# A change to a kernel

A Trainium2 kernel in raw Bass. Each change is traced through the code before it is run; then its result is given, and at the end why.

## The inputs

From the reference program:

~~~python
D_MODEL = 1024
BATCH = 1
SEQ = 256
DEPTH = 2
DEC_BATCH = 8
DEC_SEQ = 4
PAST_LEN = 2048
PAGE_SIZE = 128
D_A = D_MODEL
NA_BLOCKS = 16
CONV_W = 4
LRU_C = 8.0
H_B = 8
HD_B = D_MODEL // H_B
D_B = H_B * HD_B
ROT_DIM = HD_B // 4
ROPE_THETA = 500000.0
DILATIONS = ((128, 1), (512, 4), (2048, 16))
MAX_WINDOW = 2048
QBLOCK = 128
D_C = 2 * D_MODEL
NH_C = 4
DH_C = D_C // NH_C
QKV_BLOCK = 4
MLSTM_CHUNK = 64
D_FF = 4 * D_MODEL
N_EVEN = (DEPTH + 1) // 2
N_ODD = DEPTH // 2
EPS = 1e-6
F32 = jnp.float32
kernel_name = 'hawk_longnet_mlstm_hybrid_step'
~~~

The reference program's inputs, by name, type and shape:

~~~text
x_prompt: float32 [1, 256, 1024]
x_sample: float32 [8, 4, 1024]
state_rglru_conv: float32 [1, 8, 3, 1024]
state_rglru_h: float32 [1, 8, 1024]
cache_swa_k: float32 [1, 8, 2048, 8, 128]
cache_swa_v: float32 [1, 8, 2048, 8, 128]
state_mlstm_conv: float32 [1, 8, 3, 2048]
state_mlstm_C: float32 [1, 8, 4, 512, 512]
state_mlstm_n: float32 [1, 8, 4, 512]
state_mlstm_m: float32 [1, 8, 4]
norm_mix_pre: float32 [2, 1024]
norm_mix_post: float32 [2, 1024]
norm_ffn_pre: float32 [2, 1024]
norm_ffn_post: float32 [2, 1024]
w_ffn_up: float32 [2, 1024, 4096]
w_ffn_down: float32 [2, 4096, 1024]
w_in_ab: float32 [1, 1024, 5120]
conv_a_w: float32 [1, 4, 1024]
conv_a_b: float32 [1, 1024]
lru_wa: float32 [1, 16, 64, 64]
lru_ba: float32 [1, 1024]
lru_wx: float32 [1, 16, 64, 64]
lru_bx: float32 [1, 1024]
lru_lambda: float32 [1, 1024]
w_out_ab: float32 [1, 2048, 1024]
w_in_c: float32 [1, 1024, 4096]
conv_c_w: float32 [1, 4, 2048]
conv_c_b: float32 [1, 2048]
mlstm_wq: float32 [1, 512, 4, 4]
mlstm_wk: float32 [1, 512, 4, 4]
mlstm_wv: float32 [1, 512, 4, 4]
mlstm_w_gate: float32 [1, 6144, 8]
mlstm_b_gate: float32 [1, 8]
mlstm_norm: float32 [1, 2048]
mlstm_skip: float32 [1, 2048]
w_out_c: float32 [1, 2048, 1024]
~~~

## The kernel

This version passes the check below. Parts that the changes do not touch are left out, as marked.

~~~python
from contextlib import ExitStack
import numpy as np
import concourse.bass as bass
from concourse import mybir
F32 = mybir.dt.float32
F32R = mybir.dt.float32r
ALU = mybir.AluOpType
ACT = mybir.ActivationFunctionType
AX = mybir.AxisListType
P = 128
D = 1024
SEQ = 256
# ... lines 13 to 15 left out
T = SEQ + NS
# ... lines 17 to 23 left out
MT = D // P
H = 8
# ... lines 26 to 31 left out
NBLK = 16
DC = 2 * D
CT = DC // P
NH = 4
DH = DC // NH
ET = DH // P
QB = 4
FF = 4 * D
NEG = -1e30
KEYS = [p for p in range(PAST) if p >= PAST - DIL[1][0] or p % DIL[2][1] < NT]
NK = len(KEYS)
KT = NK // P
NKS = NK + NS
KV_SLOTS = 8
HALF_B = NB // 2
# ... lines 47 to 52 stand in the diff
DENSE = [(D, 5 * D), (2 * D, D), (D, FF), (FF, D), (D, 4 * D), (2 * D, D), (D, FF), (FF, D)]
IN_AB, OUT_AB, UP0, DOWN0, IN_C, OUT_C, UP1, DOWN1 = range(8)
UK = 8
UM = 4
W_SLOTS = 8
G_PARTS = 22
GAP = 12
OPEN, BEHIND = 3, 8
UNITS = [k // (UK * P) * (m // (UM * P)) for k, m in DENSE]
STEP0 = [UM * sum(UNITS[:i]) for i in range(8)]
OUT0 = [sum(m // P for _, m in DENSE[:i]) for i in range(8)]
NUNITS = sum(UNITS)
NSTEPS = UM * NUNITS
TILE = UK * P
PARTS = [("g_mix_pre", 2 * MT), ("g_mix_post", 2 * MT), ("g_ffn_pre", 2 * MT), ("g_ffn_post", 2 * MT),
# ... lines 68 to 85 left out
assert ITEMS % 2 == 0
# ... lines 87 to 106 left out
def program(nc, A, O):
    ctx = ExitStack()
    with ctx:
# ... lines 110 to 112 left out
        def at(name, off, *dims, dt=F32, parts=P):
            off = (off + 31) // 32 * 32
            n = int(np.prod(dims))
            assert off + 4 * n <= ARENA, (name, off + 4 * n - ARENA)
            t = nc.alloc_sbuf_tensor_at(name, [parts, n], dt, offset=arena0 + off)[:, :]
            if len(dims) == 2:
                t = t.rearrange("p (a b) -> p a b", b=dims[1])
            if len(dims) == 3:
                t = t.rearrange("p (a b c) -> p a b c", b=dims[1], c=dims[2])
            return t, (off + 4 * n + 31) // 32 * 32
# ... lines 123 to 127 left out
        w_raw, o = at("w_raw", o, W_SLOTS, TILE)
        w_lo, _ = at("w_lo", w_raw_at, W_SLOTS, TILE, dt=F32R)
# ... lines 130 to 146 left out
        xin_lo, behind_xin = at("xin_lo", o, MT, T, dt=F32R)
        hid_hi, o = at("hid_hi", behind_xin, FF // P, T, dt=F32R)
# ... lines 149 to 151 left out
        xa, o = at("xa", behind_xin, MT, ROW)
        behind_ga = o + 4 * MT * T
        v_at = o + 3 * 4 * MT * T
        gaqkv, o = at("gaqkv", o, 4 * MT, T)
        ga, q, k, v = (gaqkv[:, MT * i:MT * i + MT] for i in range(4))
        ya_hi, ya_end = at("ya_hi", o, MT, T, dt=F32R)
        ya_lo, ya_end = at("ya_lo", ya_end, MT, T, dt=F32R)
        HM = MT // 2
        xc, o = at("xc", o, HM, ROW)
        rp, o = at("rp", o, HM, ROW)
        tp, o = at("tp", o, HM, ROW)
        ip, o = at("ip", o, HM, ROW)
        assert ya_end <= o
# ... lines 165 to 167 left out
        assert kv_end <= w_parts_end
        amask, amask_end = at("amask", kv_end, 3 * P)
        assert amask_end <= w_parts_end
        kv_w = [at(f"kv_w{i}", w_raw_at + 4 * TILE * HALF_B * i, HALF_B, NK)[0] for i in range(len(IN_W))]
        kv = [t[:, i] for t in (kv_a, kv_b, *kv_w) for i in range(HALF_B)]
        cosr, o = at("cosr", o, T, parts=ROT)
        sinr, o = at("sinr", o, T, parts=ROT)
        rotm, o = at("rotm", o, ROT, parts=ROT)
        qz_a, o = at("qz_a", o, HALF_B, H * (32 + NT))
        qz = [qz_a[:, i] for i in range(HALF_B)]
        qz_of = [t[:, 0:H * 32].rearrange("p (h c) -> p h c", c=32) for t in qz]
        qz_diag = [t.rearrange("p (h c) -> p h c", c=32 + NT)[:, :, 0:NT] for t in qz]
        att, o = at("att", o, 2, 8)
        pack_a, o = at("pack_a", o, MT, (1 + NB) * CW)
        lruw_at = o
        lruw, o = at("lruw", o, 2 * MT, P)
        lrut, o = at("lrut", o, 8, MT)
        smask_at = o
        smask, o = at("smask", o, NK + 2 * NS)
# ... lines 187 to 198 stand in the diff
        pvs, o = at("pvs", smask_at, D)
        pS = [at("pS_0", rot_at, 3 * P)[0], at("pS_1", o, 3 * P)[0]]
        pTp = [at("pTp_0", o + 4 * 3 * P, 3 * P)[0], at("pTp_1", ya_end, 3 * P)[0]]
        assert o + 2 * 4 * 3 * P <= rot_at and ya_end + 4 * 3 * P <= kv_at
        xm, o = at("xm", behind_xin, CT, ROW)
        behind_xm = o
        z, o = at("z", o, CT, T)
        y1_hi, _ = at("y1_hi", behind_xm, CT, T, dt=F32R)
        y1_lo, _ = at("y1_lo", behind_xin, CT, T, dt=F32R)
        xms, o = at("xms", o, CT, NS)
        qkvw, o = at("qkvw", o, 3, CT, QB)
        bmask, o = at("bmask", o, P)
        hs4, fold_at = at("hs4", o, DH)
        hs_junk, fold_at = at("hs_junk", fold_at, DH, parts=NS)
        fold, o = at("fold", o, 2 * CT, NS)
# ... lines 214 to 242 left out
        assert o <= work + 4 * 3 * CT * (2 * NH + P)
# ... lines 244 to 254 left out
        assert o <= convt_end
# ... lines 256 to 258 left out
        assert o <= behind_xin
        bc, o = at("bc", rstd_at, 2, NBC)
        qn, o = at("qn", o, ET, NS)
        assert o <= phase
        slot = 4 * HD2 * DH
        slots_at = ([spare_at + slot * i for i in range(C_EARLY)] + [spare_at - 2 * slot, spare_at - slot, w_hi_at - slot]
                    + [phase + slot * i for i in range(3)])
# ... lines 266 to 271 left out
        assert o <= slots_at[6]
# ... lines 273 to 282 left out
        def samples(row_ap, lo, n):
            if len(row_ap.shape) == 2:
                return row_ap[:, S0:ROW].rearrange("p (b c) -> p b c", c=LONG)[:, :, lo:lo + n]
            return row_ap[:, :, S0:ROW].rearrange("p m (b c) -> p m b c", c=LONG)[:, :, :, lo:lo + n]
# ... lines 287 to 307 left out
        raw_in = [sem(f"raw_in{s}") for s in range(W_SLOTS)]
# ... lines 309 to 339 left out
        ya_hi_ready = sem("ya_hi_ready")
        ya_ready = sem("ya_ready")
# ... lines 342 to 354 left out
        yb_hi_ready = sem("yb_hi_ready")
        yb_ready = sem("yb_ready")
# ... lines 357 to 414 left out
        y1s_hi = sem("y1s_hi")
        y1s_ready = sem("y1s_ready")
        y1_full = sem("y1_full")
        y1_hi_ready = sem("y1_hi_ready")
        y1_ready = sem("y1_ready")
        block = ctx.enter_context(nc.Block())
        def loop(eng, n, body, peel_first=True, peel_last=False):
            a, b = (1 if peel_first else 0), (n - 1 if peel_last else n)
            if peel_first:
                body(0)
            if b - a > 1:
                with eng.Fori(a, b) as i:
                    body(i)
            elif b > a:
                body(a)
# ... lines 430 to 436 stand in the diff
            by_dve = USES[u % len(USES)] in DVE_READS
            n = sum(1 for j in range(u + 1) if (USES[j % len(USES)] in DVE_READS) == by_dve)
            return (stage_read_v if by_dve else stage_read_a), n
        def quad_slots(n):
            c = next(c for c in range(len(BY_SLOT)) if n in BY_SLOT[c])
            return range(HALF_B * c, HALF_B * c + HALF_B), kv_in[c], BY_SLOT[c].index(n) + 1
        def ab_use(name):
            return AB_USES.index(name)
        def ab_reads(u):
            by_act = AB_USES[u][0] in "ri"
            reads_of = [4 if name[1] == "0" and name[0] in "qk" else 1 for name in AB_USES]
            n = sum(reads_of[j] for j in range(u + 1) if (AB_USES[j][0] in "ri") == by_act)
            return (ab_read_a if by_act else ab_read_v), n
        def ab_fills(u):
            return sum(4 if name in ("q0", "k0") else 1 for name in AB_USES[:u + 1])
# ... lines 452 to 468 left out
        def _(sp):
# ... lines 470 to 472 left out
            def weight_rounds(a, b):
                with sp.Fori(a, b) as i:
                    for s in range(W_SLOTS):
                        sp.wait_ge(step_done, W_SLOTS * i + s - W_SLOTS + 1)
                        weights(W_SLOTS * i + s, s)
            def cache_quad(n):
                slots, full, nth = quad_slots(n)
                for b4, s in enumerate(slots):
                    if n in IN_W:
                        sp.wait_ge(step_done, STEP0[OUT_AB] - W_SLOTS + UM * (IN_W.index(n) + 1))
                    elif nth > 1:
                        sp.wait_ge(kv_free, HALF_B * max(m for c in BY_SLOT if n in c for m in c if m < n) + b4 + 1)
                    sp.dma_start(kv[s], A["kv"][HALF_B * n + b4]).then_inc(full, 16)
            sp.dma_start(x, A["x"]).then_inc(x_in, 16)
            for s in range(W_SLOTS):
                weights(s, s)
            cache_quad(0)
            cache_quad(1)
            for g in range(W_SLOTS, STEP0[OUT_AB]):
                sp.wait_ge(step_done, g - W_SLOTS + 1)
                weights(g, g % W_SLOTS)
                if g - W_SLOTS + 1 in K_AT:
                    cache_quad(K_AT.index(g - W_SLOTS + 1) + 2)
            for n in (15, 18, 16, 17, 19):
                cache_quad(n)
            def weights_over(slot):
                sp.wait_ge(kv_free, HALF_B * (BY_SLOT[2 + slot // UM][-1] + 1))
# ... lines 500 to 508 stand in the diff
            sp.wait_ge(ropep_done, 8)
            sp.dma_start(O["k"], k.rearrange("p h t -> p (h t)")).then_inc(kv_stored, 16)
            sp.wait_ge(scanned, 2)
            store_cols(sp, O["pack_a"], pack_a.rearrange("p m c -> p (m c)"))
            weight_rounds(STEP0[OUT_AB] // W_SLOTS + 1, STEP0[IN_C] // W_SLOTS + 1)
            sp.wait_ge(step_done, STEP0[IN_C])
            sp.wait_ge(x_new, 2 * MT)
            for dst, name in ((qkvw, "qkvw"), (wgate, "wgate"), (bmask, "bmask"), (sel, "sel"), (tri, "tri"), (stri, "stri"),
                              (four_eyes, "four_eyes"), (gsel, "gsel"), (sel3, "sel3"), (gsml, "gsml")):
                sp.dma_start(dst, A[name]).then_inc(consts_c_in, 16)
            def c_load(i):
                h, r = divmod(i, ITEMS)
                b, half = ORDER[r]
                s = i % C_SLOTS
                if b < NB:
# ... lines 524 to 537 left out
            weight_rounds(STEP0[IN_C] // W_SLOTS + 1, STEP0[OUT_C] // W_SLOTS)
# ... lines 539 to 563 left out
            weight_rounds(STEP0[OUT_C] // W_SLOTS + 1, NSTEPS // W_SLOTS)
# ... lines 565 to 572 left out
        def _(act):
            order = Tally(act, a_order)
            def act_hi(l, it, base):
                g = base + 8 * it + l
                if not (isinstance(g, int) and g < UM):
                    act.wait_ge(step_done, g - UM + 1)
                act.wait_ge(raw_in[l % W_SLOTS], 16 * (base // W_SLOTS + it + l // W_SLOTS + 1))
                act.activation(w_hi[:, l % UM], w_raw[:, l % W_SLOTS], ACT.Copy).then_inc(hi_ready, 1)
            def steps(ph, groups, evac):
                base = STEP0[ph]
                def body(it):
                    for l in range(8 * groups):
                        here = isinstance(it, int)
                        ahead = ph == OUT_AB and here and it == 0 and l + 2 < UM
                        if not (ahead or here and base + 8 * groups * it + l + 2 in STOPS):
                            act_hi(l + 2, groups * it, base)
                        if here and base + 8 * groups * it + l + 1 in (STEP0[UP0], STEP0[IN_C], STEP0[UP1]):
                            act_hi(l + 3, groups * it, base)
# ... lines 591 to 603 left out
            def norm_in(s, n, gain, layer, between=None, ph=None):
                if ph:
                    act_hi(OPEN, 0, STEP0[ph])
                for m in range(MT):
                    if n:
                        act.wait_ge(x_new, MT * (n - 1) + m + 1)
                    act.activation(xin_hi[:, m], x[:, m], ACT.Copy, scale=pcol(gain, layer * MT + m)
# ... lines 611 to 614 left out
                for g in range(OPEN + 1, BEHIND if ph else 0):
                    act_hi(g, 0, STEP0[ph])
                stat_std(s)
            def block_out(ph, s, per, gain, layer):
                groups = max(1, per // 2)
                def evac(it, l):
# ... lines 621 to 628 left out
                    act.activation(y[:, m], out, ACT.Copy, scale=pcol(gain, layer * MT + m)
# ... lines 630 to 632 left out
            def mlp_up(ph, n):
                def evac(it, l):
# ... lines 635 to 640 left out
                    act.activation(hid_hi[:, bass.ds(m, 1)].rearrange("p a t -> p (a t)"), relu2[:, l % 2], ACT.Copy
# ... lines 642 to 645 left out
                def body(it):
                    for l in range(8):
# ... lines 648 to 650 left out
                        act_hi(l + 3, it, base)
# ... lines 652 to 659 left out
            for m in range(MT):
                act.activation(xin_hi[:, m], x[:, m], ACT.Copy, scale=pcol("g_mix_pre", m)).then_inc(xin_hi_ready, 1)
            act_hi(0, 0, 0)
            act_hi(1, 0, 0)
            stat_squares(0, lambda m: x[:, m], lambda m: None)
            act_hi(2, 0, 0)
            act_hi(3, 0, 0)
# ... lines 667 to 673 left out
            def gates(g, m):
                c = m // HM
                if c and m % HM == 0:
# ... lines 677 to 679 left out
                act.activation((rp, ip)[g][:, m % HM, PAD:ROW], ps[:, 6 + ab_use(name) % 2, 0:CONV], ACT.Sigmoid,
                               bias=pcol(("lru_ba", "lru_bx")[g], m)).then_inc(ab_read_a, 1)
            def decays(c):
# ... lines 683 to 685 left out
                act.wait_ge(*ab_reads(ab_use(f"i{HM * c + HM - 1}")))
                for m in range(HM):
                    order.mark(act.activation(tp[:, m, PAD:ROW], rp[:, m, PAD:ROW], ACT.Tanh,
                                              scale=lrut[:, 7, c * HM + m:c * HM + m + 1]))
                order.wait()
                for m in range(HM):
                    last = act.activation(rp[:, m, PAD:ROW], rp[:, m, PAD:ROW], ACT.Exp,
                                          scale=lrut[:, 6, c * HM + m:c * HM + m + 1])
# ... lines 694 to 697 left out
            def branch_gelu(c):
                act.wait_ge(out_taken, 24 + HM * (c + 1))
                own = ga[:, c * HM:c * HM + HM]
# ... lines 701 to 704 left out
            for g in range(STEP0[OUT_AB]):
                if 2 <= g < STEP0[OUT_AB] - 2:
                    act_hi(g + 2, 0, 0)
# ... lines 708 to 722 left out
                if 35 <= g < 39:
                    for m in range(2):
                        gates((g - 35) // 2, HM + 2 * ((g - 35) % 2) + m)
                if g == 38:
                    decays(1)
            def probabilities(f):
                for i in range(2):
                    act.wait_ge(spt_ready, 2 * f + i + 1)
                    if i == 0:
                        act.activation(pT[:, 0:4, P * f:P * f + P], ps[:, 0, :].rearrange("p (k r) -> p k r", k=4),
                                       ACT.Copy).then_inc(spt_taken, 1)
                    else:
                        act.activation(pT[:, 4:7, P * f:P * f + P],
                                       ps[:, 1, 0:3 * P].rearrange("p (k r) -> p k r", k=3), ACT.Copy
                                       ).then_inc(spt_taken, 1)
                        act.activation(pT[0:NS, 7, P * f:P * f + P], ps[0:NS, 1, 3 * P:4 * P], ACT.Copy
                                       ).then_inc(spt_taken, 1)
            def values_turned(r):
# ... lines 741 to 743 left out
                act.activation(vtok[0:n, tt, 512 * half:512 * half + 512], ps[0:n, VT_BANKS[r], :], ACT.Copy
# ... lines 745 to 748 left out
            def sample_sums(f):
                act.wait_ge(own_pv, 2 * (f + 1))
                if f:
                    act.wait_ge(syb_ready, f)
                act.activation(pvs.rearrange("p (a b) -> p a b", a=2), ps[:, 2 - 2 * f:4 - 2 * f, :], ACT.Copy
                               ).then_inc(spv_taken, 1)
            def sample_out(f):
                act.wait_ge(syb_ready, f + 1)
                c0 = SEQ + NS // 2 * f
                act.activation(yb_hi[:, :, c0:c0 + NS // 2], ps[:, 2 + 2 * f, 0:P].rearrange("p (h t) -> p h t", h=H),
                               ACT.Copy).then_inc(ybs_hi_ready, 1)
# ... lines 760 to 766 left out
            def prompt_turned(h):
# ... lines 768 to 770 left out
                act.activation(pTp[h % 2], ps[:, 6, 0:3 * P], ACT.Copy).then_inc(pt_taken, 1)
            def prompt_out(h):
# ... lines 773 to 775 left out
                if h == 0:
                    act.activation(first_out, out, ACT.Copy).then_inc(first_copied, 1)
                    act.wait_ge(first_copied, 1)
                    out = first_out
                act.activation(yb_hi[:, h, 0:SEQ], out, ACT.Copy).then_inc(yb_hi_ready, 1)
            prompt_exp(0)
            values_turned(4)
            values_turned(5)
            sample_exp(1)
            prompt_exp(1)
            input_roots(1)
            prompt_turned(0)
            prompt_out(0)
            act.wait_ge(scanned, 2)
            prompt_turned(1)
# ... lines 791 to 810 stand in the diff
            norm_in(2, 1, "g_ffn_pre", 0, ph=UP0)
            mlp_up(UP0, 0)
            block_out(DOWN0, 3, 4, "g_ffn_post", 0)
            norm_in(4, 2, "g_mix_pre", 1, ph=IN_C)
            def conv_first(m):
                if m >= 4:
                    act.wait_ge(xcc_ready, m - 3)
                act.activation(convt[:, m % 4, 0:CONV], xm[:, m, PAD:ROW], ACT.Identity,
                               scale=pcol("conv_c_w", (CW - 1) * CT + m), bias=pcol("conv_c_b", m)
                               ).then_inc(conv0_ready, 1)
            def conv_silu(m):
                act.wait_ge(convc_ready, m + 1)
                c = convt[:, m % 4, 0:CONV]
                act.activation(xcc[:, m, 0:SEQ], c[:, 0:SEQ], ACT.Silu)
                act.activation(seqs(xcc[:, m, SEQ:T]),
                               c[:, SEQ:SEQ + NB * LONG].rearrange("p (b c) -> p b c", c=LONG)[:, :, PAD:LONG],
                               ACT.Silu).then_inc(xcc_ready, 1)
            def row_samples(m):
                act.activation(seqs(xms[:, m]), samples(xm[:, m], PAD, NT), ACT.Copy).then_inc(xms_ready, 1)
            def gate_parts():
                act.wait_ge(gparts_ready, 4)
                act.activation(gparts, ps[:, 4, 0:T], ACT.Copy).then_inc(gparts_copied, 1)
# ... lines 833 to 851 left out
            for g in range(UM * UNITS[IN_C]):
                if g + 2 >= BEHIND and base + g + 2 not in STOPS:
                    act_hi(g + 2, 0, base)
# ... lines 855 to 872 left out
            def qk(h):
                for e in range(ET):
                    act.activation(qf[:, e], staged(h, f"q{e}")[:, 0:T], ACT.Copy).then_inc(stage_read_a, 1)
                for e in range(ET):
                    act.activation(kf[:, e], staged(h, f"k{e}")[:, 0:T], ACT.Copy, scale=DH ** -0.5
                                   ).then_inc(stage_read_a, 1)
            def keys_by_token(h):
                for tt in range(2):
                    act.activation(ktok[:, tt], staged(h, f"kt{tt}"), ACT.Copy, scale=DH ** -0.5
                                   ).then_inc(stage_read_a, 1)
            act.wait_ge(gcol_ready, 1)
            act.activation(tokg.rearrange("p a b -> p (a b)"), ps[:, 5, 0:4 * NH], ACT.Copy)
            act.activation(tokg_s.rearrange("p a b -> p (a b)"), ps[0:NS, 5, 4 * NH:6 * NH], ACT.Copy)
            act.activation(w3, ps[0:3 * NS, 5, 6 * NH:7 * NH], ACT.Copy, scale=DH ** -0.5)
            act.activation(seln, sel3[:, 1], ACT.Copy).then_inc(gcol_taken, 1)
# ... lines 888 to 890 left out
            def own_keys(h):
                act.activation(kst[:, h % 2], staged(h, "ks")[0:3 * NS], ACT.Copy, scale=w3[:, h:h + 1]
                               ).then_inc(kst_hi_ready, 1)
            def values_by_token(h):
                for tt in range(2):
                    src = staged(h, f"vt{tt}")
                    act.activation(vtk[:, tt], src, ACT.Copy)
                    act.activation(vw[:, tt], src, ACT.Copy, scale=tokg[:, tt, NH + h:NH + h + 1]
                                   ).then_inc(stage_read_a, 1)
                src = staged(h, "vs")
                act.activation(vtk_s, src[0:NS], ACT.Copy)
                act.activation(vst[:, h % 2], src[0:3 * NS], ACT.Copy).then_inc(vst_hi_ready, 1)
            def head_rows(h):
                act.activation(bc[:, h % 2, 0:512], staged(h, "bc0"), ACT.Copy).then_inc(stage_read_a, 1)
                act.activation(bc[:, h % 2, 512:NBC], staged(h, "bc1")[:, 0:NBC - 512], ACT.Copy
# ... lines 906 to 912 left out
            def own_values(h, b):
                n = NB * h + b
                act.wait_ge(stage_read_v, reads(use(h, "vs"))[1])
                if n >= 2:
                    ho, bo = divmod(n - 2, NB)
                    act.wait_ge(c_mm, item(ho, bo, 1) + 1)
                act.activation(vb[:, n % 2], vst[:, h % 2], ACT.Copy, scale=sel3[:, 0, b:b + 1]).then_inc(vb_ready, 1)
# ... lines 920 to 923 left out
            def prompt_state(h, half):
# ... lines 925 to 929 left out
                act.activation(cring[s], ps[:, banks_of(i):banks_of(i) + HD2, :], ACT.Copy).then_inc(p_new, 1)
            def sample_high(c):
                ms = slice(2 * ET * c, 2 * ET * c + 2 * ET)
                act.wait_ge(y1s_full, c + 1)
                act.activation(y1_hi[:, ms, SEQ:T], hs_f[:, ms], ACT.Copy).then_inc(y1s_hi, 1)
            def chunk(h, b):
# ... lines 936 to 948 left out
                if b in (2, 3):
                    if h + 1 == NH:
                        act_hi(b - 2, 0, STEP0[OUT_C])
# ... lines 952 to 961 left out
                if b == (6 if h + 1 < NH else 4):
                    act.wait_ge(y1_full, h + 1)
                    act.activation(y1_hi[:, ET * h:ET * h + ET, 0:SEQ], hT, ACT.Copy).then_inc(y1_hi_ready, 1)
                if b == 7:
                    act.wait_ge(hs_psum, h + 1)
                    act.activation(hs4, ps[:, 2, :], ACT.Copy).then_inc(hs_copied, 1)
# ... lines 968 to 970 left out
                    act.activation(hs[:, h], ps[0:NS, 3, :], ACT.Copy).then_inc(hs_taken, 1)
# ... lines 972 to 980 left out
            own_values(0, 0)
            for h in range(NH):
                for b in range(NB):
                    if b + 1 < NB:
                        own_values(h, b + 1)
                    elif h + 1 < NH:
                        own_values(h + 1, 0)
# ... lines 988 to 999 left out
        def _(dve):
            order = Tally(dve, v_order)
            def dve_lo(l, it, base):
                dve.wait_ge(hi_ready, base + 8 * it + l + 1)
                dve.tensor_tensor(w_lo[:, l % W_SLOTS], w_raw[:, l % W_SLOTS], w_hi[:, l % UM], ALU.subtract
                                  ).then_inc(lo_ready, 1)
            def steps(ph, groups, evac, peel_first=False):
                base = STEP0[ph]
                def body(it):
                    for l in range(8 * groups):
                        here = isinstance(it, int)
                        behind = peel_first and here and it == 0 and l + 2 < (UM if ph == OUT_AB else BEHIND)
# ... lines 1012 to 1027 left out
            def norm_in(s, n, gain, layer, new=None, between=None, ph=None):
                def low(m):
# ... lines 1030 to 1032 left out
                    dve.scalar_tensor_tensor(xin_lo[:, m], x[:, m], pcol(gain, layer * MT + m), xin_hi[:, m],
                                             ALU.mult, ALU.subtract).then_inc(xin_ready, 1)
# ... lines 1035 to 1113 left out
            def dst_ab(g):
# ... lines 1115 to 1120 left out
                else:
                    dst = (q, k, None, ga, v)[kind]
                    dve.tensor_tensor(dst[:, m], src, rstd, ALU.mult).then_inc(out_taken, 1)
            def rope_samples(name, w):
                own = w[0:ROT, :, SEQ:T]
                turned = rot[:, 0:H * NS].rearrange("p (h t) -> p h t", h=H)
                cos8 = cosr[:, SEQ:T].unsqueeze(1).to_broadcast([ROT, H, NS])
                sin8 = sinr[:, SEQ:T].unsqueeze(1).to_broadcast([ROT, H, NS])
# ... lines 1129 to 1132 left out
                dve.tensor_tensor(turned, ps[0:ROT, 6 + u % 2, 0:H * NS].rearrange("p (h t) -> p h t", h=H), sin8, ALU.mult
# ... lines 1134 to 1148 left out
            def conv(m):
                dst = xc[:, m % HM, PAD:ROW]
                dve.wait_ge(out_taken, 2 * MT + m + 1)
                if m >= HM:
# ... lines 1153 to 1170 left out
            def recurrence(c):
                dve.wait_ge(b_root, c + 1)
                order.after(dve.tensor_tensor(ip[:, :, PAD:ROW], ip[:, :, PAD:ROW], tp[:, :, PAD:ROW], ALU.mult))
                h0 = par[:, AT["h0"] + c * HM * NB:AT["h0"] + (c + 1) * HM * NB].rearrange("p (m b) -> p m b", b=NB)
# ... lines 1175 to 1178 left out
                for m in range(HM):
# ... lines 1180 to 1182 left out
                order.mark(dve.tensor_copy(pack_a[:, c * HM:c * HM + HM, PAD], tp[:, :, S0 - 1]))
                dve.tensor_copy(pack_a[:, c * HM:c * HM + HM, CW:].rearrange("p m (b c) -> p m b c", c=CW)[:, :, :, PAD],
                                samples(tp, LONG - 1, 1)[:, :, :, 0]).then_inc(scanned, 1)
            def gated(c):
                dve.wait_ge(gelu_ready, c + 1)
                own = ga[:, c * HM:c * HM + HM]
# ... lines 1189 to 1210 left out
            for g in range(STEP0[OUT_AB]):
                if 2 <= g < STEP0[OUT_AB] - 2:
# ... lines 1213 to 1223 left out
                if 18 <= g < 18 + HM:
# ... lines 1225 to 1240 left out
                if g in (28, 30, 32, 33):
                    conv(HM + (28, 30, 32, 33).index(g))
# ... lines 1243 to 1267 left out
            def prompt_low(h):
                f = h % 2
                dve.wait_ge(yb_hi_ready, h + 1)
                out = ps[:, 7, SEQ * f:SEQ * f + SEQ] if h else first_out
                dve.tensor_tensor(yb_lo[:, h, 0:SEQ], out, yb_hi[:, h, 0:SEQ], ALU.subtract).then_inc(yb_ready, 1)
            def sample_low(f):
                dve.wait_ge(ybs_hi_ready, f + 1)
                c0 = SEQ + NS // 2 * f
                dve.tensor_tensor(yb_lo[:, :, c0:c0 + NS // 2], ps[:, 2 + 2 * f, 0:P].rearrange("p (h t) -> p h t", h=H),
                                  yb_hi[:, :, c0:c0 + NS // 2], ALU.subtract).then_inc(ybs_ready, 1)
            sample_max(1)
            prompt_softmax(0)
            prompt_scale(0)
            prompt_softmax(1)
            sample_scale(1)
            prompt_scale(1)
            recurrence(1)
# ... lines 1285 to 1302 stand in the diff
                dve_lo(l, 0, STEP0[OUT_AB])
            sample_low(1)
            steps(OUT_AB, 1, lambda it, l: None, peel_first=True)
            norm_in(2, 1, "g_ffn_pre", 0, residual(1), ph=UP0)
            mlp_up(UP0, 0)
            steps(DOWN0, 2, lambda it, l: None)
            norm_in(4, 2, "g_mix_pre", 1, residual(3), ph=IN_C)
            def dst_c(it, l, m):
                src = ps[:, UM + m if m < OPEN else m % UM, 0:T]
                if m < CT:
                    dve.tensor_tensor(xm[:, m, PAD:S0], src[:, 0:SEQ], rstd[:, 0:SEQ], ALU.mult)
                    dve.tensor_tensor(samples(xm[:, m], PAD, NT), seqs(src[:, SEQ:T]), seqs(rstd[:, SEQ:T]), ALU.mult
                                      ).then_inc(out_taken, 1)
                else:
                    dve.tensor_tensor(z[:, m - CT], src, rstd, ALU.mult
                                      ).then_inc(out_taken, 1)
# ... lines 1319 to 1342 left out
            def gate_chain():
                dve.wait_ge(gact, 2)
                order.after(dve.scalar_tensor_tensor(gf[:, PAD:ROW], gf[:, PAD:ROW], 0.0, gt[:, PAD:ROW],
                                                     ALU.min, ALU.subtract))
# ... lines 1347 to 1355 left out
                order.after(dve.tensor_tensor(gi[:, PAD:ROW], gi[:, PAD:ROW], gb[:, PAD:ROW], ALU.subtract))
# ... lines 1357 to 1360 left out
                ens = slice(R_ENS, R_ENS + NS)
                nms = slice(R_NEGMS, R_NEGMS + NS)
# ... lines 1363 to 1367 left out
                order.mark(dve.tensor_tensor(rows[:, R_EN:R_EN + SEQ], rows[:, R_NEGM:R_NEGM + SEQ], gb[:, PAD:S0], ALU.subtract))
                order.mark(dve.tensor_tensor(seqs(rows[:, ens]), seqs(rows[:, nms]), samples(gb, PAD, NT), ALU.subtract))
                m0_t = m0.unsqueeze(2).to_broadcast([NH, NB, NT])
                order.mark(dve.tensor_tensor(seqs(rows[:, R_INTER:R_INTER + NS]), m0_t, samples(gM, PAD, NT), ALU.subtract))
                order.mark(dve.tensor_tensor(rows[:, R_DECAY:R_DECAY + NB], m0, samples(gM, LONG - 1, 1)[:, :, 0], ALU.subtract))
                order.mark(dve.tensor_scalar(gw_c[:, 0:SEQ], gg_c[:, 0:SEQ], gM[:, S0 - 1:S0], None, ALU.subtract))
                for i in range(3):
                    order.mark(dve.tensor_tensor(seqs(gw_c[:, SEQ + NS * i:SEQ + NS * i + NS]), seqs(gg_c[:, SEQ:T]),
                                                 samples(gM, LONG - 1, 1).to_broadcast([NH, NB, NT]), ALU.subtract))
# ... lines 1377 to 1397 left out
            def keys_low(h):
                dve.wait_ge(kst_hi_ready, h + 1)
                q2 = slice(2 * NS, 3 * NS)
                dve.scalar_tensor_tensor(kst[q2, h % 2], staged_v(h, "ks")[q2], w3[q2, h:h + 1], kst[q2, h % 2],
                                         ALU.mult, ALU.subtract).then_inc(stage_read_v, 1)
            def values_low(h):
                dve.wait_ge(vst_hi_ready, h + 1)
                q1 = slice(NS, 2 * NS)
                dve.tensor_tensor(vst[q1, h % 2], staged_v(h, "vs")[q1], vst[q1, h % 2], ALU.subtract
# ... lines 1407 to 1452 left out
            def sample_stats(c):
                two = slice(2 * c, 2 * c + 2)
# ... lines 1455 to 1459 left out
            def sample_scales(c):
                two = slice(2 * c, 2 * c + 2)
# ... lines 1462 to 1468 left out
            def of_heads(c):
                return slice(2 * ET * c, 2 * ET * c + 2 * ET)
# ... lines 1471 to 1490 left out
            def sample_low(c):
                dve.wait_ge(y1s_hi, c + 1)
                dve.tensor_tensor(y1_lo[:, of_heads(c), SEQ:T], hs_f[:, of_heads(c)], y1_hi[:, of_heads(c), SEQ:T],
                                  ALU.subtract).then_inc(y1s_ready, 1)
            def chunk(h, b):
# ... lines 1496 to 1538 left out
                if b == (7 if h + 1 < NH else 4):
                    dve.wait_ge(y1_hi_ready, h + 1)
                    dve.tensor_tensor(y1_lo[:, ET * h:ET * h + ET, 0:SEQ], hT, y1_hi[:, ET * h:ET * h + ET, 0:SEQ],
                                      ALU.subtract).then_inc(y1_ready, 1)
# ... lines 1543 to 1572 left out
        def _(pool):
# ... lines 1574 to 1584 left out
            def hidden_low(n):
                def body(it):
                    for l in range(2):
                        m = 2 * it + l
                        pool.wait_ge(hid_hi_ready, 32 * n + m + 1)
                        pool.tensor_tensor(hid_lo[:, bass.ds(m, 1)].rearrange("p a t -> p (a t)"), relu2[:, l],
                                           hid_hi[:, bass.ds(m, 1)].rearrange("p a t -> p (a t)"), ALU.subtract
# ... lines 1592 to 1651 left out
            for i, c0 in enumerate((0, NH)):
                gs = slice(NH * i, NH * i + NH)
# ... lines 1654 to 1678 left out
        def _(pe):
            def step(ph, g, l, parts, start, stop, first=None, o=None):
# ... lines 1681 to 1685 left out
                for kk in range(UK):
                    if first:
                        first(kk)
                    hi, lo = parts(kk)
                    ws = slice(kk * P, kk * P + P)
                    pe.matmul(out, w_hi[:, j, ws], hi, start=start and kk == 0, stop=False)
                    pe.matmul(out, w_hi[:, j, ws], lo, start=False, stop=False)
                    last = pe.matmul(out, w_lo[:, l % W_SLOTS, ws], hi, start=False, stop=stop and kk == UK - 1)
# ... lines 1694 to 1732 left out
            def opening(ph, n):
# ... lines 1734 to 1738 left out
                for kk in range(UK):
                    ws = slice(kk * P, kk * P + P)
# ... lines 1741 to 1757 left out
            def rope_samples(name, w, taken):
                pe.wait_ge(out_taken, taken)
                pe.matmul(ab_stage(name)[0:ROT, 0:H * NS].rearrange("p (h t) -> p h t", h=H), rotm, w[0:ROT, :, SEQ:T],
# ... lines 1761 to 1767 left out
            def lru_gate(g, m):
                pe.wait_ge(conv_ready, m + 1)
                pe.matmul(ab_stage(f"{'ri'[g]}{m}")[:, 0:CONV], lruw[:, g * MT + m], xc[:, m % HM, PAD:ROW],
# ... lines 1771 to 1775 left out
            def sample_scores(n):
                f, h = divmod(n, H)
                pe.wait_ge(qz_ready, HALF_B * (f + 1))
                if n == H:
                    pe.wait_ge(ss_taken, 3)
                slots = tiles_of(n)
                for c in range(2):
                    for b4, s in enumerate(slots):
                        last = pe.matmul(ps[32 * b4:32 * b4 + 32, 4 + c, 0:NK // 2], qz_of[b4][:, h],
                                         kv[s][:, c * NK // 2:(c + 1) * NK // 2],
                                         start=h == 0, stop=h == H - 1, skip_group_check=True)
                        if c:
                            last.then_inc(kv_free, 1)
            def own_scores(f):
                pe.wait_ge(rope_done, 2)
                for h in range(H):
                    for b4 in range(HALF_B):
                        last = pe.matmul(ps[32 * b4:32 * b4 + 32, 5, NK // 2:NK // 2 + NS], qz_of[b4][:, h], k[:, h, SEQ:T],
                                         start=False, stop=h == H - 1, skip_group_check=True)
                        if h == H - 1:
                            last.then_inc(own_ready, 1)
            for g in range(STEP0[OUT_AB]):
# ... lines 1798 to 1819 left out
                if 33 <= g < 37:
                    for m in range(2):
                        lru_gate((g - 33) // 2, HM + 2 * ((g - 33) % 2) + m)
            own_scores(1)
            def probabilities(f):
# ... lines 1825 to 1827 left out
                for kt in range(KT + 1):
                    n = P if kt < KT else NS
                    last = pe.transpose(ps[0:n, kt // 4, P * (kt % 4):P * (kt % 4) + P], sS[f][:, P * kt:P * kt + n], ident)
                    if kt % 4 == 3:
                        last.then_inc(spt_ready, 1)
            pe.wait_ge(out_taken, OUT0[OUT_AB])
            probabilities(0)
            for u in (len(AB_USES) - 2, len(AB_USES) - 1):
                pe.wait_ge(*ab_reads(u))
            def turn_values(r):
                tt, half = divmod(r, 2)
                n = P if tt < 2 else NS
                if r >= 4:
                    pe.wait_ge(vt_taken, r - 3)
                for i in range(4):
                    last = pe.transpose(ps[0:n, VT_BANKS[r], P * i:P * i + P], v[:, 4 * half + i, P * tt:P * tt + n], ident)
# ... lines 1844 to 1855 stand in the diff
                        last = pe.matmul(out, pT[:, kt, c0:c0 + 32], kv[s][:, P * kt:P * kt + P],
                                         start=kt == 0 and h % 4 == 0, stop=False, skip_group_check=True)
                        if kt == KT - 1:
                            last.then_inc(kv_free, 1)
            def own_values(f):
                for half in range(2):
                    pe.matmul(ps[:, 2 - 2 * f + half, :], pT[0:NS, KT, P * f:P * f + P],
                              vtok[0:NS, 2, 512 * half:512 * half + 512], start=False, stop=True,
                              skip_group_check=True).then_inc(own_pv, 1)
            def sample_out(f):
                pe.wait_ge(spv_taken, f + 1)
                for h in range(H):
                    c0 = NS // 2 * h
                    last = pe.matmul(ps[:, 2 + 2 * f, c0:c0 + NS // 2], pvs[:, HD * h:HD * h + HD],
                                     ident.rearrange("p (b c) -> p b c", c=32)[:, :, NT * h:NT * h + NT],
                                     start=True, stop=True, skip_group_check=True)
                last.then_inc(syb_ready, 1)
            pe.wait_ge(ss_taken, 6)
            pe.wait_ge(ropep_done, H)
# ... lines 1875 to 1881 left out
            def ab(kk):
                return (ya_hi[:, kk], ya_lo[:, kk]) if kk < MT else (yb_hi[:, kk - MT], yb_lo[:, kk - MT])
            def out_step(g):
                u = g // UM
                step(OUT_AB, STEP0[OUT_AB] + g, g, lambda kk: ab(UK * (u % 2) + kk), u % 2 == 0, u % 2 == 1, None,
                     OUT0[OUT_AB] + UM * (u // 2) + g % UM)
            prompt_scores(0)
            pe.wait_ge(spt_taken, 3)
            pe.wait_ge(vt_taken, 4)
            sample_values(0)
            turn_values(4)
            turn_values(5)
            for h in range(H):
                f = h % 2
                if h + 1 < H:
# ... lines 1897 to 1906 stand in the diff
                else:
                    pe.wait_ge(vt_taken, 6)
# ... lines 1909 to 1914 stand in the diff
                elif h:
                    pe.wait_ge(yb_ready, h)
                out = ps[:, 7, SEQ * f:SEQ * f + SEQ]
                own = slice(HD * h, HD * h + HD)
                pe.matmul(out[:, 0:P], vtok[:, 0, own], pTp[f][:, 0:P], start=True, stop=True)
# ... lines 1920 to 1938 stand in the diff
                out_step(g)
            mean(1)
            from_norm(UP0, 1, 2)
            steps(DOWN0, 4, lambda kk: (hid_hi[:, kk], hid_lo[:, kk]), hidden=0, peel=False)
            mean(3)
            def gate_group(r):
                return ps[NS * r:NS * r + NS, 4, :]
            def gate_products():
                pe.wait_ge(fold_ready, 4)
                pe.wait_ge(xcc_ready, CT)
                pe.wait_ge(xms_ready, CT)
                for m0 in range(0, CT, 4):
                    for r in range(4):
                        pe.matmul(gate_group(r)[:, 0:T], fold[:, m0 + r], xcc[:, m0 + r], start=m0 == 0, stop=False,
                                  skip_group_check=True)
# ... lines 1954 to 2014 left out
            def keys_by_token(h):
                for tt in range(2):
                    by_token(h, f"kt{tt}", 1, lambda m: xcc[:, m, P * tt:P * tt + P])
# ... lines 2018 to 2029 left out
            def scores(h):
                pe.wait_ge(stage_read_a, reads(use(h, "k3"))[1])
                out = staged(h, "sc")
                for lo, hi, ks, c0 in ((0, SEQ, 0, 0), (P, SEQ, P, 2 * P)):
                    for e in range(ET):
                        pe.matmul(out[:, c0:c0 + hi - lo], kf[:, e, ks:ks + P], qf[:, e, lo:hi],
# ... lines 2036 to 2053 left out
            def numerators(h):
# ... lines 2055 to 2058 left out
                for e in range(ET):
                    out = ps[:, 4 + e // 2, SEQ * (e % 2):SEQ * (e % 2) + SEQ]
                    es = slice(P * e, P * e + P)
# ... lines 2062 to 2065 left out
            def key_sums(h, tiles):
                out = staged(h, "n") if 0 in tiles else ps[:, 6 + use(h, "n") % 2]
                for e in tiles:
                    c0 = (NB + 2) * e
                    es = slice(P * e, P * e + P)
# ... lines 2071 to 2093 left out
            def outer(h, b, half):
# ... lines 2095 to 2103 left out
                for d in range(HD2):
                    e = HD2 * half + d
                    es = slice(P * e, P * e + P)
# ... lines 2107 to 2237 left out
def lay_out(i):
# ... lines 2239 to 2256 left out
    keys = f["cache_swa_k"][0][:, KEYS].transpose(0, 2, 3, 1).reshape(2, HALF_B, H, P, NK)
    vals = f["cache_swa_v"][0][:, KEYS].reshape(NB, KT, P, H, HD).transpose(0, 3, 2, 1, 4).reshape(2, HALF_B, H, P, NK)
    keys, vals = (a.transpose(0, 2, 1, 3, 4).reshape(NB * H, P, NK) for a in (keys, vals))
# ... lines 2260 to 2269 left out
OUTS = {"x": (P, MT * T), "k": (P, H * T), "v": (P, H * T), "pack_a": (P, MT * (1 + NB) * CW),
# ... lines 2271 to 2299 left out
~~~

## The check

Each version is built for the chip and then run in the instruction-level simulator with its race detector on. The run must end, and the outputs must be finite and agree with the reference within bounds. A version can fail by a data race, a semaphore race, a deadlock, NaN or inf, wrong values, a read of memory that it has not written, or a refusal by the build. The simulator fills memory that was never written with NaN and refuses most reads of bytes that still belong to an earlier tile.

## Change 1, to the kernel above

~~~diff
--- before.py
+++ after.py
@@ -47,6 +47,7 @@
 QUADS = 2 * NB * H // HALF_B
 K_AT = [10, 12, 14, 16, 18, 20, 22, 24, 26, 27, 29, 30, 32, 33, 35, 37]
 IN_W = (18, 19)
+KT_FIRST = 3
 V_AT = [(1, 2, 3), (4,), (5,), (6,), (7,), (8,), (9,), (10,)]
 BY_SLOT = [[*range(0, 17, 2), 20, 24, 27, 30], [*range(1, 18, 2), 21, 25, 28, 31], [18, 22], [19, 23, 26, 29]]
 assert sorted(sum(BY_SLOT, [])) == list(range(QUADS))
@@ -187,12 +188,12 @@
         sS_0, o = at("sS_0", o, NKS)
         rot_at = o
         rot, o = at("rot", o, 2 * SEQ, parts=ROT)
-        yb_hi, o = at("yb_hi", behind_xin, H, T, dt=F32R)
-        yb_lo, o = at("yb_lo", o, H, T, dt=F32R)
-        assert o <= behind_ga
         vtok, o = at("vtok", phase, 3, D)
         sS_1, o = at("sS_1", o, NKS)
         assert o <= behind_xin
+        yb_hi, o = at("yb_hi", o, H, T, dt=F32R)
+        yb_lo, o = at("yb_lo", o, H, T, dt=F32R)
+        assert o <= behind_ga
         sS = [sS_0, sS_1]
         pT, o = at("pT", lruw_at, KT + 1, 2 * P)
         assert o <= lruw_at + 4 * 2 * MT * P
@@ -430,7 +431,7 @@
             if peel_last and n - 1 >= a:
                 body(n - 1)
         def out_bank(ph, l):
-            return (UM - 1 - l % UM) if ph == OUT_AB else l % UM
+            return (3, 2, 5, 6)[l % UM] if ph == OUT_AB else l % UM
         def use(h, name):
             return len(USES) * h + USES.index(name)
         def reads(u):
@@ -500,9 +501,9 @@
                 weights(STEP0[OUT_AB] + slot, slot)
             for n in range(20, QUADS):
                 cache_quad(n)
-                if n in (27, 28):
+                if n >= 27 and n < 31:
                     weights_over(n - 27)
-            for slot in range(2, W_SLOTS):
+            for slot in range(4, W_SLOTS):
                 weights_over(slot)
             sp.wait_ge(out_taken, OUT0[OUT_AB])
             sp.dma_start(O["v"], v.rearrange("p h t -> p (h t)")).then_inc(kv_stored, 16)
@@ -791,20 +792,22 @@
             prompt_exp(2)
             prompt_out(1)
             act.wait_ge(ya_full, 2)
-            act.activation(ya_hi, ga, ACT.Copy).then_inc(ya_hi_ready, 1)
             for h in range(2, H):
                 if h + 1 < H:
                     prompt_exp(h + 1)
+                if h in (2, 4):
+                    ms = slice(2 * h - 4, 2 * h)
+                    act.activation(ya_hi[:, ms], ga[:, ms], ACT.Copy).then_inc(ya_hi_ready, 1)
                 if h == 2:
                     probabilities(1)
                 prompt_turned(h)
                 prompt_out(h)
-            sample_sums(0)
+                if h == 5:
+                    sample_sums(0)
             sample_out(0)
-            for l in range(UM - 1):
+            for l in range(UM):
                 act_hi(l, 0, STEP0[OUT_AB])
             sample_sums(1)
-            act_hi(UM - 1, 0, STEP0[OUT_AB])
             sample_out(1)
             act.activation(root, tiny[:, 0:1], ACT.Sqrt)
             block_out(OUT_AB, 1, 2, "g_mix_post", 0)
@@ -1285,18 +1288,23 @@
             prompt_softmax(2)
             gated(1)
             prompt_scale(2)
+            def branch_low(c):
+                ms = slice(HM * c, HM * c + HM)
+                dve.wait_ge(ya_hi_ready, c + 1)
+                dve.tensor_tensor(ya_lo[:, ms], ga[:, ms], ya_hi[:, ms], ALU.subtract).then_inc(ya_ready, 1)
+                dve.wait_ge(ya_ready, c + 1)
+            prompt_low(0)
             prompt_softmax(3)
-            dve.wait_ge(ya_hi_ready, 1)
-            dve.tensor_tensor(ya_lo, ga, ya_hi, ALU.subtract).then_inc(ya_ready, 1)
-            dve.wait_ge(ya_ready, 1)
-            prompt_low(0)
             prompt_low(1)
             prompt_scale(3)
+            branch_low(0)
             prompt_low(2)
             for h in range(3, H):
                 if h + 1 < H:
                     prompt_softmax(h + 1)
                     prompt_scale(h + 1)
+                if h == 5:
+                    branch_low(1)
                 prompt_low(h)
             sample_low(0)
             for l in range(UM):
@@ -1844,12 +1852,12 @@
                 last.then_inc(vt_ready, 1)
             for r in range(4):
                 turn_values(r)
-            def sample_values(n):
+            def sample_values(n, lo=0, hi=KT):
                 f, h = divmod(n, H)
-                if n == H:
+                if n == H and lo == 0:
                     pe.wait_ge(spt_taken, 6)
                 slots = tiles_of(2 * H + n)
-                for kt in range(KT):
+                for kt in range(lo, hi):
                     for b4, s in enumerate(slots):
                         c0 = P * f + 32 * b4
                         out = ps[32 * b4:32 * b4 + 32, 2 - 2 * f + h // 4, HD * (h % 4):HD * (h % 4) + HD]
@@ -1897,10 +1905,10 @@
                     prompt_scores(h + 1)
                 if h == 2:
                     probabilities(1)
-                for n in V_AT[h]:
+                for n in V_AT[h][:-1]:
                     sample_values(n)
-                if H - 1 in V_AT[h]:
-                    own_values(0)
+                quad = V_AT[h][-1]
+                sample_values(quad, 0, KT_FIRST)
                 pe.wait_ge(p_ready, h + 1)
                 if h:
                     pe.wait_ge(pt_taken, h)
@@ -1909,6 +1917,11 @@
                 for i in range(3):
                     last = pe.transpose(ps[:, 6, P * i:P * i + P], pS[f][:, P * i:P * i + P], ident)
                 last.then_inc(pt_ready, 1)
+                sample_values(quad, KT_FIRST, KT)
+                if quad == H - 1:
+                    own_values(0)
+                if h + 1 == H:
+                    sample_out(0)
                 pe.wait_ge(pt_taken, h + 1)
                 if h == 1:
                     pe.wait_ge(first_copied, 1)
@@ -1920,19 +1933,19 @@
                 pe.matmul(out[:, P:SEQ], vtok[:, 0, own], pTp[f][:, P:2 * P], start=True, stop=False)
                 pe.matmul(out[:, P:SEQ], vtok[:, 1, own], pTp[f][:, 2 * P:3 * P], start=False, stop=True
                           ).then_inc(pv_ready, 1)
-            sample_out(0)
             sample_values(11)
-            pe.wait_ge(ya_ready, 1)
+            pe.wait_ge(ya_ready, 2)
             out_step(0)
             sample_values(12)
             pe.wait_ge(ybs_ready, 1)
             out_step(1)
-            for n in range(13, 16):
-                sample_values(n)
+            sample_values(13)
+            out_step(2)
+            sample_values(14)
+            sample_values(15)
             own_values(1)
+            out_step(3)
             sample_out(1)
-            out_step(2)
-            out_step(3)
             pe.wait_ge(yb_ready, H)
             pe.wait_ge(ybs_ready, 2)
             for g in range(UM, UM * UNITS[OUT_AB]):
~~~

### Trace

1. The hunks in order.
 - `KT_FIRST = 3`: new constant.
 - `yb_hi`, `yb_lo` move from `behind_xin` to just after `sS_1`.
 - `out_bank` for OUT_AB: 3,2,1,0 becomes 3,2,5,6.
 - SP: slots 0..3 are loaded after quads 27..30, slots 4..7 afterwards.
 - ACT: `ya_hi` in two halves (h=2, h=4); `sample_sums(0)` at h=5; all four `act_hi` before `sample_sums(1)`.
 - DVE: `branch_low(0)`, `branch_low(1)`; `prompt_low(0)` comes earlier.
 - PE: `sample_values` takes a kt range; the last quad of each head is split round the pS transposes; `sample_out(0)` moves into h=7; `ya_ready` wait becomes 2; out steps are interleaved differently.

2. Addresses of `yb`. T=288, so one 8-row buffer is 8·288·4 = 9216 B and the pair is 18432 B. `vtok` is 12288 B, and NK=896 gives `sS_1` 928·4 = 3712 B, so `yb_hi` starts at phase+16000. The line placing `phase` relative to `xin_hi` is left out. If the two xin buffers fill phase to `behind_xin` (18432 B), `yb_lo` lies at `behind_xin`+6784 to +16000. `ga` starts after `xa` (8 rows of 315 floats, 10080 B, on that row length) and ends at +19296. The assert `o <= behind_ga` holds.

3. Does `yb_lo` overwrite `ga` before it is read? In that layout, head h sits at +6784+1152h and ga[m] at +10080+1152m. Heads 0 and 1 end at +9088, below ga. Head 2 ends at +10240 and touches ga[0]; heads 3 to 5 end at +13696, inside ga[0..3] (ga[4] starts at +14688). Head 6 ends at +14848 and touches ga[4]; head 7 touches ga[4] and ga[5]. DVE issues `prompt_low(0)`, `prompt_low(1)`, then `branch_low(0)`, then `prompt_low(2)`. `branch_low(1)` comes at h=5, before `prompt_low(5)`. Each ends in `dve.wait_ge(ya_ready, c + 1)`, so its ga reads are complete; ACT's reads are complete by `ya_hi_ready`. `sample_low(0)` comes after both.

4. `yb_hi` covers +(-2432) to +6784: the tail of `xin_lo` and most of `xa`. PE's IN_AB reads of `xin_lo` precede the products taken in `wait_ge(out_taken, OUT0[OUT_AB])`. The conv reads of xa precede the attention tail; the old `yb_hi` already covered the same xa rows. The next `xin_lo` writes need `x_new`, which follows `mean(1)` and all OUT_AB matmuls. Where `y` and `first_out` lie is left out, so a clash with them cannot be formed.

5. Halves of ya. ACT h=2: `slice(0, 4)`; h=4: `slice(4, 8)`, both after `ya_full` 2. Together they cover 8 rows. DVE waits 1, then 2, matching HM=4. PE reads `ab(kk)` for all of ya at `out_step(0)` and now waits for `ya_ready` 2. ACT's first half needs only `prompt_exp(3)`, whose softmax DVE has issued earlier. `branch_low(1)` follows `prompt_scale(6)`, while ACT's second half follows `prompt_exp(5)`. No cycle appears.

6. `prompt_low(0)` before `prompt_softmax(3)`: its `yb_hi_ready` 1 comes from `prompt_out(0)`, issued on ACT before the loop. `prompt_low(1)` needs `prompt_out(1)`, also before the loop. PE h=2 waits for `yb_ready` 2, and `prompt_low(1)` no longer sits behind ya. PE h=6 waits for 6, from `prompt_low(5)`, behind `branch_low(1)`, which ACT has fed at h=4. Closed.

7. Split values. h=0 runs quads 1 and 2 whole, 3 as kt 0..2 then 3..6. h=4 splits 7, then `own_values(0)`. h=5 splits 8: `n == H and lo == 0` waits `spt_taken` 6 once, before its first write to banks 0,1. h=7 splits 10. Could a start bit clear a sum? `start=kt == 0 and h % 4 == 0` still fires once per bank and quadrant; the transposes between the halves write bank 6. `kv_free` still fires only at kt=6, four times per quad. `tiles_of` is not printed; any wait inside repeats an already met level.

8. `sample_sums(0)` at ACT h=5 waits `own_pv` 2, from PE h=4. It writes pvs, 4096 B over smask (3840 B) and the first 256 B of `sS_0`. ACT passed `probabilities(1)` at h=2, so both softmaxes and the `sS_0` transposes are over. PE h=7 `sample_out(0)` waits `spv_taken` 1, then writes bank 2, already copied out. `sample_sums(1)` keeps its `syb_ready` 1 wait.

9. Banks of the out steps. `out_step(0)` uses bank 3, copied out by `spv_taken` 1. `out_step(1)` uses bank 2 after `ybs_ready` 1, hence after both readers. `out_step(2)` uses bank 5: own scores were taken with `ss_taken` 6; if prompt scores live there, head 7's were read before `p_ready` 8. `out_step(3)` uses bank 6 after `pt_taken` 8. `vt_taken` 6 covers the turned values. `sample_out(1)` stays in bank 4 and f=1 sums in banks 0,1, so no open group shares a bank with an out step. The PSUM page of the Trainium skill makes a first matmul clear the whole 2 KiB bank over its quadrants; here that harms nothing.

10. Later use of banks 5 and 6. `opening(UP0)` appears to use banks 4..6, as `UM + m if m < OPEN` shows for IN_C. It needs xin, hence x_new, hence the evacuated y. Whether `step` and the evacuator both call `out_bank`, and which bank `mean` uses, is left out.

11. SP. kv_w[0] is 14336 B within raw slots 0..3 (16384 B), last read by quad 22; `weights_over(0..3)` waits 4·23=92. Slots 4..7 wait 4·30=120. `cache_quad(30)` waits for quad 27, value quad 11, which PE runs before `out_step(0)`. `cache_quad(31)` waits for value quad 12, and slot 3 no longer depends on that. Every slot 0..7 is loaded once.

12. `act_hi(3)`: g=43 waits `step_done` 40, reached at IN_AB's end, and `raw_in[3]`. It no longer waits for `own_pv` 4. Could `w_hi[3]` lie over `kv_a`, `kv_b` or `amask`, still in use? The `w_hi` placement is left out; `w_hi[0..2]` were already written without that wait. PE's `out_step(3)` comes before `sample_out(1)` and needs only `hi_ready`/`lo_ready` for l=3, which ACT and DVE issue before blocking on sample 1. `act_hi(4)` waits `step_done` 41, from `out_step(0)`. No deadlock.

13. Weighing. No printed line gives a fault. The riskiest new access is `yb_lo` of heads 2 to 7 over ga, closed by `dve.wait_ge(ya_ready, c + 1)` placed before `prompt_low(2)` and `prompt_low(5)`. What remains is unseen placement: `y`, `first_out`, `w_hi[3]` and the bank of `mean`. The forecast is a pass.

Verdict before the run: it passes the check (chance of passing: 79 in 100).

### Result

The version passed the check. It also gave the right result on a Trainium2 chip.

## Why change 1 passed

A near version failed with a data race:

~~~text
RaceCondition: Single-core race (core 0)
WRITE(yb_lo_94) without proper synchronization with prior op READ(gaqkv_70) which is Activation instruction #132, but this WRITE is only synchronized with Activation instructions through #131.
Prior Instruction I-1364 : ACT Activation out=[dt.float32r@ya_hi_71_set:[[2304, 128], [1, 1152]]] in=[dt.float32@gaqkv_70_set:[[9216, 128], [1, 1152]], 0, 1, 0] func=ActivationFunctionType.Copy  update:S[ya_hi_ready]++1
[cut]
~~~

From that version to this one (the hunks that bear on the fault; 2 others are left out):

~~~diff
--- before.py
+++ after.py
@@ -189,10 +189,10 @@
         rot_at = o
         rot, o = at("rot", o, 2 * SEQ, parts=ROT)
-        yb_hi, o = at("yb_hi", behind_xin, H, T, dt=F32R)
-        yb_lo, o = at("yb_lo", o, H, T, dt=F32R)
-        assert o <= behind_ga
         vtok, o = at("vtok", phase, 3, D)
         sS_1, o = at("sS_1", o, NKS)
         assert o <= behind_xin
+        yb_hi, o = at("yb_hi", o, H, T, dt=F32R)
+        yb_lo, o = at("yb_lo", o, H, T, dt=F32R)
+        assert o <= behind_ga
         sS = [sS_0, sS_1]
         pT, o = at("pT", lruw_at, KT + 1, 2 * P)
@@ -796,11 +796,11 @@
                 if h + 1 < H:
                     prompt_exp(h + 1)
+                if h in (2, 4):
+                    ms = slice(2 * h - 4, 2 * h)
+                    act.activation(ya_hi[:, ms], ga[:, ms], ACT.Copy).then_inc(ya_hi_ready, 1)
                 if h == 2:
                     probabilities(1)
                 prompt_turned(h)
                 prompt_out(h)
-                if h in (3, 4):
-                    ms = slice(HM * (h - 3), HM * (h - 3) + HM)
-                    act.activation(ya_hi[:, ms], ga[:, ms], ACT.Copy).then_inc(ya_hi_ready, 1)
                 if h == 5:
                     sample_sums(0)
@@ -1289,8 +1289,14 @@
             gated(1)
             prompt_scale(2)
+            def branch_low(c):
+                ms = slice(HM * c, HM * c + HM)
+                dve.wait_ge(ya_hi_ready, c + 1)
+                dve.tensor_tensor(ya_lo[:, ms], ga[:, ms], ya_hi[:, ms], ALU.subtract).then_inc(ya_ready, 1)
+                dve.wait_ge(ya_ready, c + 1)
             prompt_low(0)
             prompt_softmax(3)
             prompt_low(1)
             prompt_scale(3)
+            branch_low(0)
             prompt_low(2)
             for h in range(3, H):
@@ -1298,11 +1304,7 @@
                     prompt_softmax(h + 1)
                     prompt_scale(h + 1)
+                if h == 5:
+                    branch_low(1)
                 prompt_low(h)
-                if h in (4, 5):
-                    ms = slice(HM * (h - 4), HM * (h - 4) + HM)
-                    dve.wait_ge(ya_hi_ready, h - 3)
-                    last = dve.tensor_tensor(ya_lo[:, ms], ga[:, ms], ya_hi[:, ms], ALU.subtract)
-                    if h == 5:
-                        last.then_inc(ya_ready, 1)
             sample_low(0)
             for l in range(UM):
~~~

The easiest break was `yb_lo` lying over `ga` while the branch product was still being read. `branch_low(c)` keeps it right: `dve.wait_ge(ya_hi_ready, c + 1)` ends ACT's read of that half, and `dve.wait_ge(ya_ready, c + 1)` ends DVE's own read. `branch_low(0)` stands before `prompt_low(2)`, and `branch_low(1)` before `prompt_low(5)`.

In the near version `yb_lo` began 9216 B past `behind_xin` and `ga` 10080 B past it (8 rows of 315 floats). Head 3 then filled +12672 to +13824, inside the first four rows of `ga`. Its `prompt_low(3)` waited only for `yb_hi_ready` 4, from `prompt_out(3)`, and ACT issued the `ya_hi` copy just after that. The message fits: the write is ordered through ACT #131, while the `[1, 1152]` read, four rows of 288, is #132. That the write is head 3 is likely; the message prints no head.

The rule is in the message: a write must be synchronized with the earlier read. The move behind `sS_1` also matters. At the old place head 0 ended at +10368, over `ga[0]`, and `prompt_low(0)` runs before `branch_low(0)`. At the new place, if `behind_xin` is phase+18432, heads 0 and 1 end below `ga`. The old place with the new order was not run.

The trace in hindsight. The forecast was right. Step 3 decided it: it placed each head of `yb_lo` against the rows of `ga` and set both halves' waits before the first overlapping write.

Steps 2 and 3 rest on a guessed distance of 18432 B from `phase` to `behind_xin`. Steps 4, 10 and 12 left open the places of `y`, `first_out` and `w_hi[3]`, the bank of `mean` and the banks of the opening. The simulator's pass shows no conflict there under its rules, but does not show the placements. The chip run gave the right result; one such run does not prove every ordering.

To carry over. When a buffer is laid over another and its writes are moved ahead of the old buffer's last reads, compute each slice's byte range and check that a wait on the last reader of those bytes precedes the first overlapping write.
